# SBUF padding re-laid across the weight, ring, t_all and FFN pools, and the first gate/up quartet put into the common product order

A Trainium2 kernel in Tile, reviewed for correctness before it was run.

## The reference

~~~python
import math
import jax, jax.numpy as jnp
from jax import lax
import numpy as np
D_MODEL = 2048
BATCH = 1
SEQ = 512
DEPTH = 1
MIX_WIDTH = D_MODEL
ATTN_WIDTH = MIX_WIDTH // 2
CONV_WIDTH = MIX_WIDTH - ATTN_WIDTH
N_HEADS = 8
HEAD_DIM = ATTN_WIDTH // N_HEADS
QK_DIM = HEAD_DIM // 2
CONV_K = 3
D_FF = ((8 * D_MODEL + 3 * 256 - 1) // (3 * 256)) * 256
N_BUCKETS = 32
MAX_DISTANCE = 128
Q_BLOCK = 128
NORM_EPS = 1e-6
SUBLN_EPS = 1e-5
IN_COLS = 3 * ATTN_WIDTH + 3 * CONV_WIDTH
kernel_name = "hybrid_diffattn_shortconv_sandwich"
def rms_norm(x, g, eps=NORM_EPS):
    xf = x.astype(jnp.float32)
    y = xf * lax.rsqrt(jnp.mean(xf * xf, axis=-1, keepdims=True) + eps)
    return (y * g.astype(jnp.float32)).astype(x.dtype)
def rel_bucket(dist):
    n = jnp.maximum(dist, 0)
    max_exact = N_BUCKETS // 2
    nf = jnp.maximum(n, max_exact).astype(jnp.float32)
    large = max_exact + (jnp.log(nf / max_exact) / math.log(MAX_DISTANCE / max_exact)
                         * (N_BUCKETS - max_exact)).astype(jnp.int32)
    large = jnp.minimum(large, N_BUCKETS - 1)
    return jnp.where(n < max_exact, n, large)
def diff_attention(q, k, v, lam, rel_bias):
    b, s = q.shape[0], q.shape[1]
    nb = s // Q_BLOCK
    scale = QK_DIM ** -0.5
    k_pos = jnp.arange(s, dtype=jnp.int32)
    q_blocks = q.reshape(b, nb, Q_BLOCK, N_HEADS, 2, QK_DIM).transpose(1, 0, 2, 3, 4, 5)
    starts = jnp.arange(nb, dtype=jnp.int32) * Q_BLOCK
    def block(args):
        q_blk, start = args
        q_pos = start + jnp.arange(Q_BLOCK, dtype=jnp.int32)
        dist = q_pos[:, None] - k_pos[None, :]
        bias = jnp.transpose(rel_bias[rel_bucket(dist)], (2, 0, 1)).astype(jnp.float32)
        logits = jnp.einsum('bqhcd,bkhcd->bhcqk', q_blk, k).astype(jnp.float32) * scale
        logits = logits + bias[None, :, None]
        logits = jnp.where(dist >= 0, logits, -jnp.inf)
        p = jax.nn.softmax(logits, axis=-1)
        w = (p[:, :, 0] - lam * p[:, :, 1]).astype(v.dtype)
        return jnp.einsum('bhqk,bkhe->bqhe', w, v)
    o = lax.map(block, (q_blocks, starts))
    return o.transpose(1, 0, 2, 3, 4).reshape(b, s, N_HEADS, HEAD_DIM)
def short_conv(h, w):
    return lax.conv_general_dilated(
        h, w[:, None, :].astype(h.dtype), window_strides=(1,),
        padding=[(CONV_K - 1, 0)], dimension_numbers=('NWC', 'WIO', 'NWC'),
        feature_group_count=h.shape[-1])
def setup_inputs(seed: int = 0) -> dict:
    key = jax.random.key(seed)
    ks = jax.random.split(key, 20)
    f32 = jnp.float32
    nrm = lambda k, shape, s: jax.random.normal(k, shape, f32) * s
    gain = lambda k, shape: 1.0 + 0.05 * jax.random.normal(k, shape, f32)
    return {
        "x": jax.random.normal(ks[0], (BATCH, SEQ, D_MODEL), f32),
        "w_in": nrm(ks[1], (DEPTH, D_MODEL, IN_COLS), D_MODEL ** -0.5),
        "w_out": nrm(ks[2], (DEPTH, MIX_WIDTH, D_MODEL), MIX_WIDTH ** -0.5),
        "lambda_q1": nrm(ks[3], (DEPTH, QK_DIM), 0.1),
        "lambda_k1": nrm(ks[4], (DEPTH, QK_DIM), 0.1),
        "lambda_q2": nrm(ks[5], (DEPTH, QK_DIM), 0.1),
        "lambda_k2": nrm(ks[6], (DEPTH, QK_DIM), 0.1),
        "subln_gain": gain(ks[7], (DEPTH, HEAD_DIM)),
        "conv_w": nrm(ks[8], (DEPTH, CONV_K, CONV_WIDTH), CONV_K ** -0.5),
        "conv_norm_gain": gain(ks[9], (DEPTH, CONV_WIDTH)),
        "rel_bias": nrm(ks[10], (N_BUCKETS, N_HEADS), 0.5),
        "w_gate": nrm(ks[11], (DEPTH, D_MODEL, D_FF), D_MODEL ** -0.5),
        "w_up": nrm(ks[12], (DEPTH, D_MODEL, D_FF), D_MODEL ** -0.5),
        "w_down": nrm(ks[13], (DEPTH, D_FF, D_MODEL), D_FF ** -0.5),
        "norm_mix_pre": gain(ks[14], (DEPTH, D_MODEL)),
        "norm_mix_post": gain(ks[15], (DEPTH, D_MODEL)),
        "norm_ffn_pre": gain(ks[16], (DEPTH, D_MODEL)),
        "norm_ffn_post": gain(ks[17], (DEPTH, D_MODEL)),
    }
def reference(x, w_in, w_out, lambda_q1, lambda_k1, lambda_q2, lambda_k2, subln_gain,
              conv_w, conv_norm_gain, rel_bias, w_gate, w_up, w_down,
              norm_mix_pre, norm_mix_post, norm_ffn_pre, norm_ffn_post):
    b, s, _ = x.shape
    A, C = ATTN_WIDTH, CONV_WIDTH
    split_at = [A, 2 * A, 3 * A, 3 * A + C, 3 * A + 2 * C]
    for l in range(DEPTH):
        lambda_init = 0.8 - 0.6 * math.exp(-0.3 * l)
        hn = rms_norm(x, norm_mix_pre[l])
        proj = hn @ w_in[l]
        q, k, v, gate_b, gate_c, hc = jnp.split(proj, split_at, axis=-1)
        q = q.reshape(b, s, N_HEADS, 2, QK_DIM)
        k = k.reshape(b, s, N_HEADS, 2, QK_DIM)
        v = v.reshape(b, s, N_HEADS, HEAD_DIM)
        lam = (jnp.exp(jnp.sum(lambda_q1[l].astype(jnp.float32) * lambda_k1[l].astype(jnp.float32)))
               - jnp.exp(jnp.sum(lambda_q2[l].astype(jnp.float32) * lambda_k2[l].astype(jnp.float32)))
               + lambda_init)
        a = diff_attention(q, k, v, lam, rel_bias)
        a = rms_norm(a, subln_gain[l], SUBLN_EPS) * (1.0 - lambda_init)
        a = a.reshape(b, s, A)
        c = gate_b * short_conv(gate_c * hc, conv_w[l])
        c = rms_norm(c, conv_norm_gain[l])
        mix = jnp.concatenate([a, c], axis=-1) @ w_out[l]
        x = x + rms_norm(mix, norm_mix_post[l])
        hn = rms_norm(x, norm_ffn_pre[l])
        f = (jax.nn.silu(hn @ w_gate[l]) * (hn @ w_up[l])) @ w_down[l]
        x = x + rms_norm(f, norm_ffn_post[l])
    return x
_drawn_inputs = setup_inputs
def setup_inputs(seed=0):
    import zlib
    import numpy as np
    out = dict(_drawn_inputs(seed))
    spreads = {}
    factors = {'lambda_q1': 3.938, 'lambda_k1': 2.858, 'lambda_q2': 8.0}
    for name, (base, spread) in spreads.items():
        noise = np.random.default_rng([zlib.crc32(name.encode()), seed]).standard_normal(out[name].shape)
        drawn = base * np.exp(spread * noise) if base else spread * noise
        out[name] = __import__('jax').numpy.asarray(drawn.astype(out[name].dtype))
    for name, factor in factors.items():
        out[name] = (out[name] * factor).astype(out[name].dtype)
    return out
~~~

## The kernel before

This version passed the check below.

Parts that the change does not touch are left out, as marked.

~~~python
import math
from contextlib import ExitStack
import numpy as np
import concourse.bass as bass
import concourse.tile as tile
from concourse import mybir
from concourse._compat import with_exitstack
from concourse.masks import make_identity
F32 = mybir.dt.float32
F32R = mybir.dt.float32r
AF = mybir.ActivationFunctionType
ALU = mybir.AluOpType
PSUM = bass.MemoryType.PSUM
DRAM = bass.MemoryType.DRAM
P = 128
D = 2048
S = 512
NT = S // P
KC = D // P
A = 1024
NH = 8
HD = 128
QK = 64
FF = 5632
NB = 32
MAX_DISTANCE = 128
VL = 640
EPS = 1e-6
SUB_EPS = 1e-5
NP = 20
PLACES = ("post", "pre", "spare", "x0", "x1", "x2", "x3", "x4", "x5")
LAMBDA_INIT = 0.8 - 0.6 * math.exp(-0.3 * 0)
SCALE = QK**-0.5
MASKED = -3.0e38
def bucket_rows():
    dist = S - 1 - np.arange(VL)
    n = np.maximum(dist, 0)
    exact = NB // 2
    nf = np.maximum(n, exact).astype(np.float32)
    large = exact + (np.log(nf / exact) / math.log(MAX_DISTANCE / exact) * (NB - exact)).astype(np.int32)
    b = np.where(n < exact, n, np.minimum(large, NB - 1))
    rows = np.zeros((NB, VL), np.float32)
    live = dist >= 0
    rows[b[live], np.arange(VL)[live]] = 1.0 / SCALE
    return rows
@with_exitstack
def trunk(ctx: ExitStack, tc: tile.TileContext, a, out):
    nc = tc.nc
    w_in, w_out, w_gate, w_up, w_down = (a[n][0] for n in ("w_in", "w_out", "w_gate", "w_up", "w_down"))
    x = a["x"][0]
    out = out[0]
    const = ctx.enter_context(tc.tile_pool(name="const", bufs=1))
    small = ctx.enter_context(tc.tile_pool(name="small", bufs=4))
    wp = ctx.enter_context(tc.tile_pool(name="wp", bufs=2))
    dram = ctx.enter_context(tc.tile_pool(name="dram", bufs=1, space=DRAM))
    ps = ctx.enter_context(tc.tile_pool(name="ps", bufs=4, space=PSUM))
    def mm_bank(name):
        return ps.tile([P, 512], F32, tag="mm", name=name)
    def aux_bank(name):
        return ps.tile([P, 512], F32, tag="aux", name=name)
    high = ctx.enter_context(tc.tile_pool(name="high", bufs=1, side="right"))
    acts = high.tile([P, 2 * NT * KC * P + 144], F32R, name="acts")
    act_hi, act_lo, ffn_hi, ffn_lo = (
        acts[:, o : o + NT * KC * P].rearrange("p (t k n) -> p t k n", k=KC, n=P)
        for o in (16, 144 + NT * KC * P, 0, 128 + NT * KC * P)
    )
    ring = [1]
    ring_all = high.tile([P, 4 * D + 256], F32R, name="ring_all")
    def ring_tile(n, m, shift=0):
        i = ring[0] = (ring[0] + 1) % 4
        return ring_all[:, D * i + 128 * (i // 2) + shift :][:, : n * m].rearrange("p (n m) -> p n m", n=n)
    ident = const.tile([P, P], F32, name="ident")
    make_identity(nc, ident)
    ones = const.tile([P, P], F32, name="ones")
    nc.gpsimd.memset(ones, 1.0)
    mhalf = const.tile([P, 4], F32, name="mhalf")
    nc.gpsimd.memset(mhalf, -0.5)
    def split(hi, lo, src):
        first = nc.scalar.copy(hi, src)
        second = nc.vector.tensor_tensor(out=lo, in0=src, in1=hi.bitcast(F32), op=ALU.subtract)
        return first.ins, second.ins
    def rsqrt_mean(ss, n, width, eps, name):
        v = small.tile([P, n], F32, tag=f"v{n}", name=f"v_{name}")
        nc.vector.tensor_scalar(out=v, in0=ss, scalar1=1.0 / width, scalar2=eps, op0=ALU.mult, op1=ALU.add)
        r = small.tile([P, n], F32, tag=f"r{n}", name=f"r_{name}")
        nc.gpsimd.tensor_tensor(out=r, in0=v, in1=mhalf[:, :n], op=ALU.pow)
        return r
    def load_raw(src, n, m, name):
        raw = wp.tile([P, n, m], F32, tag="raw", name=f"raw_{name}")
        nc.sync.dma_start(raw, src.rearrange("(n p) m -> p n m", p=P))
        return raw
    def ring_parts(raw, n, m):
# ... lines 93 to 95 left out
        return hi, lo
    def load_chunk(src, n, m, name, parts=None):
        raw = load_raw(src, n, m, name)
        if parts is None:
            return ring_parts(raw, n, m)
        hi, lo = parts(name)
        split(hi, lo, raw)
        return hi, lo
    def mm3_steps(o, lhi, llo, rhi, rlo, start, stop, shared=False):
        kw = {"skip_group_check": True} if shared else {}
        yield nc.tensor.matmul(o, lhsT=lhi, rhs=rhi, start=start, stop=False, **kw).ins
        yield nc.tensor.matmul(o, lhsT=lhi, rhs=rlo, start=False, stop=False, **kw).ins
# ... lines 108 to 152 left out
    start = tc.tile_pool(name="start", bufs=1)
    with start as sp:
        xts, vch, early = [], [], []
        gB = sp.tile([P, D], F32, tag="gain", name="g_norm_mix_pre")
        def load_x(t):
            xt = sp.tile([P, D], F32, tag="x", bufs=NT, name=f"x_{t}")
# ... lines 159 to 165 left out
        def part(n):
            def parts(name):
                return (
                    sp.tile([P, 4, 512], F32R, tag=f"hi{n}", name=f"hi_{name}"),
                    sp.tile([P, 4, 512], F32R, tag=f"lo{n}", name=f"lo_{name}"),
# ... lines 171 to 180 left out
        def first_norm(t):
            xn = sp.tile([P, D], F32, tag="xn", bufs=2, name=f"xn_{t}")
            ss = small.tile([P, 2], F32, tag="ss2", name=f"ss_{t}")
# ... lines 184 to 194 left out
        made_act, made_w = {}, []
        def constants(n, after=None):
            b = aux_bank("warm")
            with tc.issue_after(after) if after else ExitStack():
                for _ in range(n):
                    nc.tensor.matmul(b[:, :P], lhsT=ones, rhs=ident, start=True, stop=True)
        def v_load(q4):
            if q4 >= 2:
                vch.append(load_chunk(*v_spec(0, q4), part(q4)))
                return
            raw = load_raw(*v_spec(0, q4))
# ... lines 206 to 209 left out
        def bias_rows():
            oh = sp.tile([NB, VL], F32, tag="oh", name="oh")
            nc.sync.dma_start(oh, a["bucket_rows"])
            rb = sp.tile([NB, NH], F32, tag="rb", name="rb")
            nc.sync.dma_start(rb, a["rel_bias"])
            vec = sp.tile([NH, VL], F32, tag="vec", name="vec")
            for i in range(2):
                b = aux_bank(f"pvec_{i}")
                nc.tensor.matmul(b[:NH, : VL // 2], lhsT=rb, rhs=oh[:, i * (VL // 2) : (i + 1) * (VL // 2)], start=True, stop=True)
                nc.vector.tensor_copy(vec[:, i * (VL // 2) : (i + 1) * (VL // 2)], b[:NH, : VL // 2])
            d1 = dram.tile([NH, VL], F32, name="d1")
            nc.scalar.dma_start(d1, vec)
            d2 = dram.tile([P, NH, VL], F32, name="d2")
# ... lines 223 to 235 left out
        v_load(2)
        v_load(3)
        load_x(2)
        load_x(3)
        for q4 in range(2):
            v_part(1, q4)
        for q4 in range(2, 4):
            for t in range(2):
                v_part(t, q4)
        for t in range(2, NT):
            first_norm(t)
            if t == 2:
                d2 = bias_rows()
            for q4 in range(4):
                v_part(t, q4)
                if t == NT - 1 and q4 < 2:
                    early.append(load_chunk(*v_spec(1, q4)))
    wino = ExitStack()
    wn = wino.enter_context(tc.tile_pool(name="wino", bufs=1))
    tmp = {"v": wn.tile([P, 2, 512], F32, tag="r", bufs=2, name="r_v0_0")}
    t_all = wn.tile([P, 8 * D + 112], F32R, name="t_all")
    odd_raw = [wn.tile([P, D], F32, name=f"odd{i}") for i in range(2)]
    lamv = wn.tile([P, 4, QK], F32, name="lamv")
    for i, n in enumerate(("lambda_q1", "lambda_k1", "lambda_q2", "lambda_k2")):
        nc.sync.dma_start(lamv[:, i, :], a[n][0:1, :].broadcast_to([P, QK]))
    lamd = const.tile([P, 2], F32, name="lamd")
    for i in range(2):
        nc.vector.tensor_tensor_reduce(
            out=lamv[:, 2 * i, :], in0=lamv[:, 2 * i, :], in1=lamv[:, 2 * i + 1, :], scale=1.0, scalar=0.0,
            op0=ALU.mult, op1=ALU.add, accum_out=lamd[:, i : i + 1],
        )
    lame = const.tile([P, 2], F32, name="lame")
    nc.scalar.activation(lame, lamd, AF.Exp)
    nlam = const.tile([P, 1], F32, name="nlam")
    nc.vector.tensor_sub(nlam, lame[:, 1:2], lame[:, 0:1])
    nc.vector.tensor_scalar_add(nlam, nlam, -LAMBDA_INIT)
    gsub = const.tile([P, 1], F32, name="gsub")
    nc.sync.dma_start(gsub, a["subln_gain"].rearrange("o e -> e o"))
    nc.vector.tensor_scalar_mul(gsub, gsub, 1.0 - LAMBDA_INIT)
    gcv = const.tile([P, 8], F32, name="gcv")
    cw = const.tile([P, 3, 8], F32, name="cw")
# ... lines 277 to 280 left out
    vd = dram.tile([P, NT, A], F32, name="vd")
    qkd = dram.tile([P, NH, 2, S], F32, name="qkd")
    def evacuate(cg, t, bank):
        if t % 2 == 0 and (cg, t) != (0, 0):
            tmp["v"] = wn.tile([P, 2, 512], F32, tag="r", bufs=2, name=f"r_v{cg}_{t}")
# ... lines 286 to 290 left out
    at = ctx.enter_context(ExitStack())
    ap_ = aT = cT = v_sb = sqacc = klos = None
    def open_attn(_):
        nonlocal ap_, aT, cT, v_sb, sqacc, klos
        wino.close()
        ap_ = at.enter_context(tc.tile_pool(name="attn", bufs=1))
        v_sb = ap_.tile([P, NT, A], F32, name="v_sb")
        aT = ap_.tile([P, NH, S], F32, name="aT")
        cT = ap_.tile([P, 8, S], F32, name="cT")
        sqacc = ap_.tile([P, S], F32, name="sqacc")
        klos = [ap_.tile([P, 2, S], F32R, name=f"klo{i}") for i in range(2)]
# ... lines 302 to 327 left out
    def job_cols(w, c0, name, done):
        banks = []
        def part(half):
            def go(ch):
                (hi, lo), = ch
                for j in range(2):
                    if half == 0:
                        banks.append(mm_bank(f"pc_{name}_{j}"))
                    for k in range(8):
                        kc = 8 * half + k
                        cs = slice(j * P, (j + 1) * P)
                        mm3(banks[j], hi[:, k, cs], lo[:, k, cs], act_hi[:, :, kc, :], act_lo[:, :, kc, :], kc == 0, kc == KC - 1)
                    if half == 1:
                        done(j, banks[j])
                    yield
            return go
        for half in range(2):
            add_job([col_spec(w, c0, half, name)], part(half))
    T_PLACE = {5: 0, 7: 1, 6: 2, 4: 3}
    COLS_QK = [(n % 2) * A + (n // 2) * 256 for n in range(8)] + [5 * A, 4 * A]
    LAST_QK, CLOSE_QK = len(COLS_QK) - 1, (1, 4)
    order_qk = [
        (q, i) for q in range(LAST_QK + 1) for i in ((1, 2, 5, 7, 6, 3, 4) if q in CLOSE_QK else (1, 5, 7, 2, 6, 3, 4))
    ]
    raws_qk, operands_qk = {}, {}
    def t_part(i, part):
        return t_all[:, 112 + (2 * T_PLACE[i] + part) * D :][:, :D].rearrange("p (t k n) -> p t k n", t=2, n=P)
    def t_sums():
        for tau in range(2):
            a_, b_, c_, d_ = (odd_raw[j // 2][:, 1024 * (j % 2) :][:, :1024] for j in range(4))
            def whole(o, t, half):
                h_, l_ = (x_[:, t, 8 * half : 8 * half + 8, :].rearrange("p k n -> p (k n)").bitcast(F32) for x_ in (act_hi, act_lo))
                nc.vector.tensor_add(o, h_, l_)
            def keep(i, src):
                split(*(t_part(i, part)[:, tau].rearrange("p k n -> p (k n)") for part in range(2)), src)
            whole(a_, 2 + tau, 0)
            whole(b_, tau, 0)
            nc.vector.tensor_sub(b_, a_, b_)
            keep(5, b_)
            yield
            whole(c_, 2 + tau, 1)
            nc.vector.tensor_sub(a_, c_, a_)
            keep(7, a_)
            yield
            nc.vector.tensor_sub(b_, c_, b_)
            keep(6, b_)
            yield
# ... lines 375 to 378 left out
    def load_qk_raw(q, half):
        if half == 0:
            if q % 2 == 0:
                raws_qk[q] = [wp.tile([P, 8, 256], F32, tag="raw", name=f"raw_qk{q}_{i}") for i in range(2)]
# ... lines 383 to 388 left out
    def combine_qk(q, s):
        (p11, p21), (p12, p22) = ((r[:, :, :P], r[:, :, P:]) for r in raws_qk[q])
        if s == 1:
            tmp["s1"] = wn.tile([P, 8, P], F32, tag="s1", name=f"s1_{q}")
# ... lines 393 to 399 left out
    def prepare_qk(n):
# ... lines 401 to 411 left out
        operands_qk[n] = w
        if i == 4 and q < LAST_QK - 1:
            for half in range(2):
                load_qk_raw(q + 2, half)
    def moving_qk(i, part):
        if i in T_PLACE:
            return t_part(i, part)
        x_, t, half = (act_hi, act_lo)[part], 2 if i == 3 else 0, 0 if i == 1 else 1
        return x_[:, t : t + 2, 8 * half : 8 * half + 8, :]
    bank_qk = {}
    def steps_qk(n):
# ... lines 423 to 430 left out
        for k in range(8):
            yield from mm3_steps(
                o, w[:, 0, k, :], w[:, 1, k, :], xh[:, :, k, :], xl[:, :, k, :], k == 0 and i in (1, 5), k == 7, True
            )
    yd = dram.tile([P, 2, S], F32, name="yd")
# ... lines 436 to 445 left out
    def project(_):
# ... lines 447 to 449 left out
        for n, (q, i) in enumerate(order_qk):
            in_turn(steps_qk, n, n + 1 if i == 2 and q in CLOSE_QK else None, 4)
            st["a"], st["b"] = bank_qk[q, "a"], bank_qk.get((q, "b"))
            yield
            if i == 1:
                st["q1"] = wn.tile([P, 256], F32, tag="q1", bufs=2, name=f"q1_{q}")
                nc.scalar.copy(st["q1"], st["a"][:, :256])
            if i == 7:
                r = st["r", q] = wn.tile([P, 1024], F32, tag="r", bufs=2, name=f"r_{q}")
                q57 = wn.tile([P, 512], F32, tag="q57", name=f"q57_{q}")
                nc.scalar.copy(q57, st["b"])
                nc.vector.tensor_add(r[:, 768:], q57[:, :256], q57[:, 256:])
            if i == 6:
                u = st["u"] = wn.tile([P, 256], F32, tag="u", bufs=2, name=f"u_{q}")
# ... lines 464 to 466 left out
            if i == 4:
                mid = r[:, 256:768].rearrange("p (h n) -> p h n", h=2)
                b = st["b"].rearrange("p (h n) -> p h n", h=2)
                nc.vector.tensor_tensor(out=mid, in0=b, in1=st["u"][:, None, :].broadcast_to([P, 2, 256]), op=ALU.add)
                if q < 8:
                    h = 2 * (q // 2)
                    nc.sync.dma_start(qkd[:, h : h + 2, q % 2, :], r.rearrange("p (h n) -> p h n", h=2))
            if i == 3 and q < LAST_QK:
                combine_qk(q + 1, 1)
            while ready < n + 4:
                prepare_qk(ready)
                ready += 1
            if (q, i) == (LAST_QK, 1):
                raw_h = [load_raw(*col_spec(w_in, 5 * A + 256, half, "h1")) for half in range(2)]
            if q == LAST_QK and i in (6, 4):
                name = f"h1_{(6, 4).index(i)}"
                preloaded[name] = ring_parts(raw_h.pop(0), 8, 256)
# ... lines 484 to 489 left out
    def prepare_head(h):
        q = ap_.tile([P, 2, S], F32R, tag="q", bufs=2, name=f"q_{h}")
        k = ap_.tile([P, 2, S], F32R, tag="k", bufs=2, name=f"k_{h}")
# ... lines 493 to 504 left out
    def heads(hs):
# ... lines 506 to 509 left out
        for i in range(len(at_) + 4):
# ... lines 511 to 514 left out
            if 1 <= i <= len(at_):
                weights(*at_[i - 1], st)
            if 4 <= i and at_[i - 4][1] == NT - 1:
                head_out(at_[i - 4][0], st)
            if i < len(at_) and at_[i][1] == 1 and at_[i][0] < NH - 1:
                prepare_head(at_[i][0] + 1)
            yield
    def scores(h, qt, st):
        if qt == 0:
            bt = ap_.tile([P, S], F32, tag="bt", bufs=2, name=f"bt_{h}")
# ... lines 525 to 529 left out
            v = ap_.tile([P, NT, 2, HD], F32R, tag="v", bufs=2, name=f"v_{h}")
# ... lines 531 to 537 left out
        for c, (own, _) in enumerate(halves):
            nc.tensor.matmul(pss[c][:, :n], lhsT=q[:, c, qs], rhs=k[:, c, :n], start=True, stop=False)
            nc.tensor.matmul(pss[c][:, :n], lhsT=q[:, c, qs], rhs=klo[:, c, :n], start=False, stop=True)
        e = ap_.tile([P, 2, (384, S)[qt % 2]], F32, tag=f"e{qt % 2}", name=f"e_{h}_{qt}")
        mx = small.tile([P, 2], F32, tag="mx", name=f"mx_{h}_{qt}")
        sm = small.tile([P, 2], F32, tag="sm", name=f"sm_{h}_{qt}")
# ... lines 544 to 553 left out
        rs = small.tile([P, 2], F32, tag="rs", name=f"rs_{h}_{qt}")
# ... lines 555 to 561 left out
    def weights(h, qt, st):
# ... lines 563 to 568 left out
        whi, wlo = (
            ap_.tile([P, (384, S)[qt % 2]], F32R, tag=f"w{i}{qt % 2}", name=f"w{i}_{h}_{qt}") for i in ("hi", "lo")
# ... lines 571 to 573 left out
    def values(h, qt, st):
        an, v, w = st["an", h], st["v", h], st.pop(("w", h, qt))
        pa = aux_bank(f"pa_{h}_{qt}")
        for kt in range(qt + 1):
            ks = slice(kt * P, (kt + 1) * P)
            for i in range(2):
                nc.tensor.matmul(
                    pa[:, : 2 * HD], lhsT=w[i][:, ks], rhs=v[:, kt].rearrange("p a e -> p (a e)"),
                    start=kt == 0 and i == 0, stop=kt == qt and i == 1,
                )
        nc.scalar.copy(an[:, qt, :], pa[:, :HD])
# ... lines 585 to 587 left out
        sq = ap_.tile([P, HD], F32, tag="sq", name=f"sq_{h}")
        ssa = small.tile([P, NT], F32, tag="ssa", name=f"ssa_{h}")
        for t in range(NT):
            nc.scalar.activation(sq, an[:, t, :], AF.Square, accum_out=ssa[:, t : t + 1])
        r = rsqrt_mean(ssa, NT, HD, SUB_EPS, f"sub{h}")
        nc.vector.tensor_tensor(out=an, in0=an, in1=r[:, :, None].broadcast_to([P, NT, HD]), op=ALU.mult)
    def head_out(h, st):
        an = st.pop(("an", h))
# ... lines 596 to 600 left out
    def done_h(j, b):
        if "begun" not in held:
            held["begun"] = True
            side.append(heads(range(NH)))
        t = ap_.tile([P, S + 2], F32, tag="hs", bufs=2, name=f"hs_{j}")
# ... lines 606 to 620 left out
    def done_b(jj):
        def done(j, b):
# ... lines 623 to 627 left out
            else:
                sq = ap_.tile([P, S], F32, tag="hs", bufs=2, name=f"sq_{n}")
# ... lines 630 to 646 left out
    def conv_norm():
        yield
        p4 = aux_bank("p4")
        for t in range(NT):
            nc.tensor.matmul(p4[:, t : t + 1], lhsT=sqacc[:, t * P : (t + 1) * P], rhs=ones[:, 0:1], start=True, stop=True)
        rc = rsqrt_mean(p4[:, :NT], NT, 1024, EPS, "conv")
        dg = ap_.tile([P, NT, P], F32, tag="hs", bufs=2, name="dg")
# ... lines 654 to 657 left out
        prc = aux_bank("prc")
        nc.tensor.matmul(prc, lhsT=ones, rhs=dg.rearrange("p t n -> p (t n)"), start=True, stop=True)
        for k in range(8):
            nc.vector.scalar_tensor_tensor(
                out=cT[:, k, :], in0=prc, scalar=gcv[:, k : k + 1], in1=cT[:, k, :], op0=ALU.mult, op1=ALU.mult
            )
            split(act_hi[:, :, 8 + k, :], act_lo[:, :, 8 + k, :], as_tokens(cT[:, k, :]))
        at.close()
        yield
    def to_mix(_):
# ... lines 668 to 670 left out
            split(act_hi[:, :, k, :], act_lo[:, :, k, :], as_tokens(aT[:, k, :]))
        side.append(conv_norm())
        return
        yield
    add_job([], to_mix)
    late = {}
    ss4 = [small.tile([P, 4], F32, tag="ss4", name=f"ss4_{t}") for t in range(NT)]
    x1d = dram.tile([NT, P, D], F32, name="x1d")
    hx = dram.tile([2, P, 7, 2, NP, P], F32, name="hx")
    hl = dram.tile([2, P, 4, S], F32, name="hl")
    HEAD = 4
    STAGED = [(0, i) for i in (1, 5, 2, 7, 6, 3, 4)] + [(q, i) for q in range(1, HEAD) for i in (1, 2)]
    stg = dram.tile([len(STAGED), P, D], F32, name="stg")
    def place(tag, dtype=F32, shape=(P, D)):
        count = late["count"] = late.get("count", 0) + 1
        name = f"{tag}_{count}"
        return late["mp" if tag[0] == "m" else "fp"].tile(list(shape), dtype, tag=tag, bufs=1, name=name)
    mids = ctx.enter_context(ExitStack())
    def open_ffn(_):
        late["fp"] = ctx.enter_context(tc.tile_pool(name="ffn", bufs=1))
        for n in PLACES:
            place(n)
        late["fp"].tile([P, 512], F32, tag="qd", bufs=1, name="qd")
        late["mp"] = mids.enter_context(tc.tile_pool(name="mids", bufs=1))
        late["mix"] = [place(f"m{t}") for t in range(NT)]
        late["post"], late["pre"] = place("post"), place("pre")
        for n in ("post", "pre"):
            w = a["norm_mix_post" if n == "post" else "norm_ffn_pre"]
            nc.sync.dma_start(late[n], w[0:1, :].broadcast_to([P, D]))
        side.append(stage())
        return
        yield
    def two_parts(n):
        return lambda *_: tuple(place(f"x{n + i}", F32R, (P, 4, 512)) for i in range(2))
    def evac_mix(cg, t, b):
        m = late["mix"][t][:, cg * 512 : (cg + 1) * 512]
        nc.scalar.activation(m, b, AF.Square, accum_out=ss4[t][:, cg : cg + 1])
        nc.vector.tensor_mul(m, b, late["post"][:, cg * 512 : (cg + 1) * 512])
    def x_half(t, half):
        return late["mix"][t][:, half * 1024 : (half + 1) * 1024]
    def act_half(t, half):
# ... lines 712 to 740 left out
    def residual(t):
        macc, xt = late["mix"][t], late["x", t]
        ss = small.tile([P, 1], F32, tag="ss1", name=f"ssm_{t}")
        nc.vector.reduce_sum(ss, ss4[t], axis=mybir.AxisListType.X)
        r = rsqrt_mean(ss, 1, D, EPS, f"mix{t}")
        sx = small.tile([P, 4], F32, tag="ss4b", name=f"ssx_{t}")
# ... lines 747 to 751 left out
        ss2 = small.tile([P, 1], F32, tag="ss1", name=f"ssn_{t}")
# ... lines 753 to 773 left out
        if t == 3:
# ... lines 775 to 783 left out
            yield
    def out_spec(cg, q4, parts=None):
        return w_out[q4 * 512 : (q4 + 1) * 512, cg * 512 : (cg + 1) * 512], 4, 512, f"o{cg}_{q4}", parts
    def out_part(b, t, q4, hi, lo, first, last_):
        for k in range(4):
            kc = 4 * q4 + k
            mm3(b, act_hi[:, t, kc, :], act_lo[:, t, kc, :], hi[:, k, :], lo[:, k, :], first and k == 0, last_ and k == 3)
    def job_out(cg, q4, banks):
        def go(ch):
# ... lines 793 to 800 left out
    def out_last(ch):
        for t in range(2):
            residual_in(t)
        for t in range(NT):
# ... lines 805 to 808 left out
            for q4 in range(4):
                out_part(b, t, q4, *ch[q4], q4 == 0, q4 == 3)
                if t == NT - 1 and q4 == 1:
                    for i in range(3, 5):
                        prepare(i)
                if q4 == 3:
                    evac_mix(3, t, b)
                    side.append(residual(t))
                yield
    for cg in range(3):
        banks = []
        for q4 in range(4):
            job_out(cg, q4, banks)
            if (cg, q4) == (0, 2):
                add_job([], open_ffn)
    add_job([out_spec(3, q4, {1: two_parts(0), 2: two_parts(2)}.get(q4)) for q4 in range(4)], out_last, ahead=0)
    NC = FF // 256
    quartets = [(n // 2, n % 2) for n in range(2 * NC)]
    order = [(q, i) for p in (0, 2) for i in (1, 2) for q in (p, p + 1)]
    CLOSE, CLOSE_D = (5, 7, 12, 24), (2,)
    PLAIN, NEAR, NEAR_D = (1, 5, 7, 2, 6, 3, 4), (1, 2, 5, 7, 6, 3, 4), (1, 5, 3, 7, 2, 6, 4)
    order += [
        (q, i)
        for q in range(2 * NC)
        for i in ((5, 7, 3, 6, 4) if q == 0 else (5, 7, 6, 3, 4) if q < HEAD else NEAR if q in CLOSE else PLAIN)
    ]
    order[-3:-1] = order[-2:-4:-1]
    raws, heads_raw, operands, psq, slots, begun, made = {}, {}, {}, {}, {}, {}, {}
    def slot(kind):
        tag, first, width, count = {
            "sg": ("m0", 0, 1024, 2), "s1": ("m1", 0, 1024, 1), "q1": ("m1", 1024, 256, 2), "u": ("m1", 1536, 256, 2),
            "q57": ("m2", 0, 512, 2), "r": ("m2", 1024, 1024, 1),
        }[kind]
        if ("tmp", tag) not in late:
            late["tmp", tag] = place(tag)
        k = slots[kind] = slots.get(kind, -1) + 1
        o = first + (k % count) * width
        return late["tmp", tag][:, o : o + width]
    def quartet_cols(q, n=256):
        c, up = quartets[q]
        return (w_up if up else w_gate)[:, c * 256 : c * 256 + n].rearrange("(k p) m -> p k m", p=P)
    def load_quartet(q):
        if q % 2 == 0:
            r = [wp.tile([P, 8, 256], F32, tag="raw", name=f"raw_q{q}_{i}") for i in range(2)]
        else:
# ... lines 854 to 860 left out
    def stage():
# ... lines 862 to 867 left out
        for n, (q, i) in enumerate(STAGED):
            if q == 0 and i in (5, 7, 6, 3):
                combine(0, {5: 1, 7: 3, 6: 2, 3: 4}[i])
            w = place(f"x{2 + n % 4}", F32R)
            split(
                *(w[:, 1024 * part : 1024 * part + 1024].rearrange("p (k m) -> p k m", m=P) for part in range(2)), source(q, i)
            )
            yield
# ... lines 876 to 893 left out
    def source(q, i):
        if i in (1, 2) and 0 < q < HEAD:
            return heads_raw[q][:, 8 * (i - 1) : 8 * i, :]
        (p11, p21), (p12, p22) = ((r[:, :, :P], r[:, :, P:]) for r in raws[q])
        return {1: p11, 2: p12, 3: p12, 4: p22, 5: tmp.get("s1"), 6: p21, 7: p21}[i]
    def prepare(n):
# ... lines 900 to 902 left out
        if (q, i) in STAGED:
            if n < 2 or (q, i) in ((0, 7), (0, 6)):
                w = wp.tile([P, 16, P], F32R, tag="raw", name=f"w_{q}_{i}")
# ... lines 906 to 911 left out
        else:
            src = source(q, i)
            if i == 7 and q >= HEAD:
                combine(q, 3)
            if i == (3 if q == last_q else 6):
# ... lines 917 to 931 left out
    def in_tiles(x_):
        return x_.rearrange("p (t k n) -> p t k n", t=2, n=P)
    def moving(i, part, k):
        x_ = (ffn_hi, ffn_lo)[part]
        if i in (1, 2):
            return x_[:, 0:2, 8 * (i - 1) + k, :]
        if i in (3, 5):
            return x_[:, 2:4, (8 if i == 3 else 0) + k, :]
        return in_tiles(late[{6: 2, 7: 3, 4: 4}[i]][part])[:, :, k, :]
    def steps_of(n):
        q, i = order[n]
        pq = psq.setdefault(q, {})
# ... lines 944 to 947 left out
        if i == 6:
            pq["d"] = aux_bank(f"pd_{q}") if q < HEAD else pq["a"]
        bank, half = {1: "a0", 2: "a1" if q < HEAD else "a0", 5: "b0", 7: "b1", 3: "b0", 4: "b1", 6: "d1"}[i]
        o = pq[bank][:, 256 * int(half) :][:, :256]
        w = operands.pop(n)
        for k in range(8):
            first = k == 0 and (i in (1, 5) or (i == 6 and q < HEAD))
            yield from mm3_steps(o, w[:, 0, k, :], w[:, 1, k, :], moving(i, 0, k), moving(i, 1, k), first, k == 7, True)
    def in_turn(steps, n, later, count):
        if later:
            early = steps(later)
            for _ in range(count):
                last = next(early)
        mine, after = begun.pop((steps, n), (None, last if later else None))
        with tc.issue_after(after) if after else ExitStack():
            all_ = list(mine or steps(n))
        if later:
            begun[steps, later] = early, all_[0]
    def product(n):
        q, i = order[n]
        close, count = (i == 2 and q in CLOSE), 4
        if (q, i) == (0, 3):
            close, count = True, 7
        in_turn(steps_of, n, n + 1 if close else None, count)
    def gather(n):
        q, i = order[n]
        early, (c, up), pq = q < HEAD, quartets[q], psq[q]
        if i == (5 if early else 1):
            tmp["q1", q] = slot("q1")
            copy = nc.scalar.copy(tmp["q1", q], pq["a"][:, :256])
            if q in CLOSE and ("silu", q - 1) in tmp:
                with tc.issue_after(copy.ins):
                    tmp.pop(("silu", q - 1))()
        if i == 7:
            tmp["r", q] = slot("r") if up else slot("sg")
            if not up:
                tmp["sg", c] = tmp["r", q]
            q57 = tmp["q57", q] = slot("q57")
            nc.scalar.copy(q57, pq["b"])
            nc.vector.tensor_add(tmp["r", q][:, 768:], q57[:, :256], q57[:, 256:])
        if i == 6:
            u = tmp["u", q] = slot("u")
            nc.vector.tensor_add(u, pq["d"][:, 256:], tmp["q1", q])
            nc.vector.tensor_add(tmp["r", q][:, 768:], tmp["r", q][:, 768:], u)
# ... lines 992 to 999 left out
        b = pq["b"].rearrange("p (h n) -> p h n", h=2)
        nc.vector.tensor_tensor(out=mid, in0=b, in1=u[:, None, :].broadcast_to([P, 2, 256]), op=ALU.add)
        if not up:
            silu = lambda: nc.scalar.activation(r, r, AF.Silu)
            if q + 1 in CLOSE:
                tmp["silu", q] = silu
            else:
                silu()
    BLOCK = {1: 0, 7: 1, 2: 2, 4: 3, 5: 4, 6: 5, 3: 6}
# ... lines 1009 to 1027 left out
    def store_h(q):
# ... lines 1029 to 1032 left out
        nc.vector.tensor_tensor(out=h[:, :n], in0=h.bitcast(F32)[:, :n], in1=hi.bitcast(F32)[:, :n], op=ALU.subtract)
        for part, x_ in enumerate((hi, h)):
            if c < NP:
                nc.sync.dma_start(
                    hx[part, :, :, :, c, :].rearrange("p b t n -> p (b t) n"),
                    x_[:, :n].rearrange("p (x n) -> p x n", n=P).bitcast(F32),
                )
            else:
                k = 2 * (c - NP)
                (nc.scalar if c == NC - 1 else nc.sync).dma_start(hl[part, :, k : k + 2, :], x_[:, :n].rearrange("p (j n) -> p j n", j=2).bitcast(F32))
    FIRST = (0, 7, 14, NP)
    HALVES = ((0, 4), (4, 7))
    steps = [
        (g, cb, i, hf) for g in range(3) for cb in range(4) for i in (NEAR_D if 4 * g + cb in CLOSE_D else PLAIN) for hf in range(2)
    ]
    blocks, operands_d, slots_d, pd = {}, {}, {}, {}
# ... lines 1049 to 1053 left out
    def load_block(s, j):
# ... lines 1055 to 1057 left out
        if j in (1, 2):
            t = wp.tile([P, 8, 256], F32, tag="raw", name=f"raw_b{s}_{j}")
# ... lines 1060 to 1068 left out
    def slot_view(i, g):
# ... lines 1070 to 1076 left out
        if ("slot", i, g) not in late:
            x0 = {6: 0, 7: 2, 4: 4}[i]
            late["slot", i, g] = [place(f"x{x0 + part}", F32R) for part in range(2)]
        return [
            [x_[:, 32 + t * 1024 :][:, : n * P].rearrange("p (k n) -> p k n", n=P) for t in range(2)]
            for x_ in late["slot", i, g]
        ]
    def load_slot(i, g, tiles=(0, 1)):
        if g > 2:
            if i == 2:
                for part, x_ in enumerate((act_hi, act_lo)):
                    for t in range(2):
                        nc.sync.dma_start(
                            x_[:, t, 0:8, :].rearrange("p (a b) n -> p a (b n)", a=2).bitcast(F32), hl[part, :, 2 * t : 2 * t + 2, :]
                        )
            return
        v = slots_d[i] = slot_view(i, g)
        for t in tiles:
            for part in range(2):
                nc.sync.dma_start(v[part][t].bitcast(F32), hx[part, :, BLOCK[i], t, FIRST[g] : FIRST[g + 1], :])
    def prepare_down(n):
        if n >= len(steps):
# ... lines 1099 to 1101 left out
        ks = pairs(g, hf)
        b11, b12, b22, b21 = (blocks[s, j][:, ks.start : ks.stop, :] if (s, j) in blocks else None for j in range(4))
        if i == 5:
            nc.vector.tensor_sub(b11, b12, b11)
# ... lines 1106 to 1123 left out
    def steps_down(n):
        g, cb, i, hf = steps[n]
        s = 4 * g + cb
        ks = pairs(g, hf)
        if hf == 0 and i in (1, 5, 7, 6):
            pd[s, i] = (mm_bank if i in (1, 6) else aux_bank)(f"pd_{s}_{i}")
        bank = pd[s, {1: 1, 2: 1, 5: 5, 3: 5, 7: 7, 4: 7, 6: 6}[i]]
        w = operands_d.pop(n)
        xh, xl = slots_d[i]
        for t in range(2):
            o = bank[:, t * 256 : (t + 1) * 256]
            for j, k in enumerate(ks):
                yield from mm3_steps(
                    o, xh[t][:, k, :], xl[t][:, k, :], w[:, 0, j, :], w[:, 1, j, :],
                    i in (1, 5, 7, 6) and hf == 0 and t == 0 and j == 0, hf == 1 and t == 1 and j == len(ks) - 1, True,
                )
    def gather_down(n):
# ... lines 1141 to 1144 left out
        if "f" not in late:
            mids.close()
            late["sums"] = ctx.enter_context(tc.tile_pool(name="sums", bufs=1))
            late["f"] = late["sums"].tile([P, NT, D], F32, name="f")
# ... lines 1149 to 1159 left out
        if i == 1:
            tmp["qd"] = late["fp"].tile([P, 512], F32, tag="qd", bufs=1, name=f"qd_{s}")
# ... lines 1162 to 1179 left out
    def ffn(_):
# ... lines 1181 to 1183 left out
        for n, (q, i) in enumerate(order):
# ... lines 1185 to 1187 left out
            if n == 4:
                load_quartet(1)
            if q + 1 < HEAD and i in (6, 3):
                combine(q + 1, {6: 1, 3: 3}[i] if q else {3: 1, 6: 3}[i])
            elif q < last_q and i == 3:
                with tc.issue_after(made[q, 3][1]) if q in (HEAD - 1, HEAD) else ExitStack():
                    combine(q + 1, 1)
            while ready < n + (5 if ready < ng and order[ready] in STAGED else 4):
                prepare(ready)
                ready += 1
            if i == 7 and q > 0:
                finish(q - 1)
            if i == 6 and q > 0:
                store_h(q - 1)
            if q == last_q:
# ... lines 1203 to 1209 left out
        for n, (g, cb, i, hf) in enumerate(steps):
            in_turn(steps_down, n, n + 2 if i == 3 and hf == 0 and 4 * g + cb in CLOSE_D else None, 7)
            yield
            gather_down(n)
            while ready < min(ng + n + 4, ng + len(steps)):
                prepare(ready)
                ready += 1
            if cb == 3 and hf == 1:
                load_slot(i, g + 1)
            if g == 2 and cb == 3:
                tail_loads(i, hf)
    ch, late_x = {}, {}
# ... lines 1222 to 1228 left out
    def tail_loads(i, hf):
# ... lines 1230 to 1235 left out
        if i in (7, 3):
            cg = 0 if i == 7 else 1
            tmp["tail", cg] = tail_raw(cg, wp.tile([P, 4, 512], F32, tag="raw", name=f"raw_t{cg}"))
        if i in (7, 6):
            x0, cg = (2, 0) if i == 7 else (0, 1)
            ch[cg] = [place(f"x{x0 + part}", F32R, (P, 4, 512)) for part in range(2)]
        if i == 3:
            tail_split(0, tmp["tail", 0])
# ... lines 1244 to 1250 left out
    def down_last(_):
        for t in range(NT):
# ... lines 1253 to 1258 left out
            ssf = small.tile([P, n], F32, tag=f"ss{n}", name=f"ssf_{t}")
            for at_, (cg, c0, w_) in enumerate(pieces):
# ... lines 1261 to 1271 left out
                if at_ == n - 1:
                    ss = small.tile([P, 1], F32, tag="ss1", name=f"ssl_{t}")
                    v = small.tile([P, 1], F32, tag="v1", name=f"v_fin{t}")
                    nc.vector.reduce_sum(ss, ssf, axis=mybir.AxisListType.X)
                    mean = nc.vector.tensor_scalar(out=v, in0=ss, scalar1=1.0 / D, scalar2=EPS, op0=ALU.mult, op1=ALU.add)
                    r = small.tile([P, 1], F32, tag="r1", name=f"r_fin{t}")
# ... lines 1278 to 1295 left out
_INS = [
# ... lines 1297 to 1300 left out
def kernel(**inputs):
# ... lines 1302 to 1306 left out
    args = {
        n[3:]: nc.dram_tensor(n, v.shape, mybir.dt.from_np(v.dtype), kind="ExternalInput").ap()
        for n, v in arrays.items()
    }
    out = nc.dram_tensor("out", (1, S, D), F32, kind="ExternalOutput").ap()
# ... lines 1312 to 1316 left out
~~~

## The change

The edit changes where the matmul operands start in SBUF. It takes 112 floats of slack out of `ring_all` and `t_all`, and adds never-written `pad` tiles at the front of the `wp` and `ffn` pools. It also simplifies the start of the FFN. Quartet 0 now runs its remaining products as 5, 7, 6, 3, 4 like the other early quartets, and the early start of the product after `(0, 3)` is dropped.

~~~diff
--- before.py
+++ after.py
@@ -51,8 +51,9 @@
     out = out[0]
     const = ctx.enter_context(tc.tile_pool(name="const", bufs=1))
     small = ctx.enter_context(tc.tile_pool(name="small", bufs=4))
     wp = ctx.enter_context(tc.tile_pool(name="wp", bufs=2))
+    wp.tile([P, 96], F32, tag="pad", bufs=1, name="pad_w")
     dram = ctx.enter_context(tc.tile_pool(name="dram", bufs=1, space=DRAM))
     ps = ctx.enter_context(tc.tile_pool(name="ps", bufs=4, space=PSUM))
     def mm_bank(name):
         return ps.tile([P, 512], F32, tag="mm", name=name)
@@ -64,9 +65,9 @@
         acts[:, o : o + NT * KC * P].rearrange("p (t k n) -> p t k n", k=KC, n=P)
         for o in (16, 144 + NT * KC * P, 0, 128 + NT * KC * P)
     )
     ring = [1]
-    ring_all = high.tile([P, 4 * D + 256], F32R, name="ring_all")
+    ring_all = high.tile([P, 4 * D + 144], F32R, name="ring_all")
     def ring_tile(n, m, shift=0):
         i = ring[0] = (ring[0] + 1) % 4
         return ring_all[:, D * i + 128 * (i // 2) + shift :][:, : n * m].rearrange("p (n m) -> p n m", n=n)
     ident = const.tile([P, P], F32, name="ident")
@@ -252,9 +253,9 @@
                     early.append(load_chunk(*v_spec(1, q4)))
     wino = ExitStack()
     wn = wino.enter_context(tc.tile_pool(name="wino", bufs=1))
     tmp = {"v": wn.tile([P, 2, 512], F32, tag="r", bufs=2, name="r_v0_0")}
-    t_all = wn.tile([P, 8 * D + 112], F32R, name="t_all")
+    t_all = wn.tile([P, 8 * D], F32R, name="t_all")
     odd_raw = [wn.tile([P, D], F32, name=f"odd{i}") for i in range(2)]
     lamv = wn.tile([P, 4, QK], F32, name="lamv")
     for i, n in enumerate(("lambda_q1", "lambda_k1", "lambda_q2", "lambda_k2")):
         nc.sync.dma_start(lamv[:, i, :], a[n][0:1, :].broadcast_to([P, QK]))
@@ -350,9 +351,9 @@
         (q, i) for q in range(LAST_QK + 1) for i in ((1, 2, 5, 7, 6, 3, 4) if q in CLOSE_QK else (1, 5, 7, 2, 6, 3, 4))
     ]
     raws_qk, operands_qk = {}, {}
     def t_part(i, part):
-        return t_all[:, 112 + (2 * T_PLACE[i] + part) * D :][:, :D].rearrange("p (t k n) -> p t k n", t=2, n=P)
+        return t_all[:, (2 * T_PLACE[i] + part) * D :][:, :D].rearrange("p (t k n) -> p t k n", t=2, n=P)
     def t_sums():
         for tau in range(2):
             a_, b_, c_, d_ = (odd_raw[j // 2][:, 1024 * (j % 2) :][:, :1024] for j in range(4))
             def whole(o, t, half):
@@ -687,8 +688,9 @@
         return late["mp" if tag[0] == "m" else "fp"].tile(list(shape), dtype, tag=tag, bufs=1, name=name)
     mids = ctx.enter_context(ExitStack())
     def open_ffn(_):
         late["fp"] = ctx.enter_context(tc.tile_pool(name="ffn", bufs=1))
+        late["fp"].tile([P, 112], F32, tag="pad", bufs=1, name="pad_f")
         for n in PLACES:
             place(n)
         late["fp"].tile([P, 512], F32, tag="qd", bufs=1, name="qd")
         late["mp"] = mids.enter_context(tc.tile_pool(name="mids", bufs=1))
@@ -829,9 +831,9 @@
     PLAIN, NEAR, NEAR_D = (1, 5, 7, 2, 6, 3, 4), (1, 2, 5, 7, 6, 3, 4), (1, 5, 3, 7, 2, 6, 4)
     order += [
         (q, i)
         for q in range(2 * NC)
-        for i in ((5, 7, 3, 6, 4) if q == 0 else (5, 7, 6, 3, 4) if q < HEAD else NEAR if q in CLOSE else PLAIN)
+        for i in ((5, 7, 6, 3, 4) if q < HEAD else NEAR if q in CLOSE else PLAIN)
     ]
     order[-3:-1] = order[-2:-4:-1]
     raws, heads_raw, operands, psq, slots, begun, made = {}, {}, {}, {}, {}, {}, {}
     def slot(kind):
@@ -964,12 +966,9 @@
         if later:
             begun[steps, later] = early, all_[0]
     def product(n):
         q, i = order[n]
-        close, count = (i == 2 and q in CLOSE), 4
-        if (q, i) == (0, 3):
-            close, count = True, 7
-        in_turn(steps_of, n, n + 1 if close else None, count)
+        in_turn(steps_of, n, n + 1 if i == 2 and q in CLOSE else None, 4)
     def gather(n):
         q, i = order[n]
         early, (c, up), pq = q < HEAD, quartets[q], psq[q]
         if i == (5 if early else 1):
~~~

## The check

The check is the build for the chip, then a run in the instruction-level simulator with its race detector on. The run must end, and the outputs must be finite and agree with the reference within bounds. The ways it can end:

A. it passes
B. a data race: two accesses to the same memory (SBUF, PSUM or DRAM) that nothing orders, a PSUM bank conflict among them
C. a semaphore race: a wait that different increments can meet, or an increment or clear that is not ordered with a wait and can change what the wait sees
D. deadlock or hang: instructions wait on each other for ever, whether the build finds the cycle, the simulator stops, or the run times out
E. NaN or inf turns up in an output or on the way
F. wrong values: finite, but they differ from the reference by more than the check allows
G. a read of memory that was never written or still holds another tile's data, or an access out of bounds
H. the build refuses the kernel: no space, an operand or instruction that the hardware rules do not allow, or a check of the builder such as low-precision accumulation
I. the chip stops the program with an error

## The review, before the run

**Space.** `wp` grows by 384 B per partition and `ring_all` shrinks by 448 B.
- The start and attention phases therefore lose 64 B each. The wino phase loses 512 B, because `t_all` also gives up 448 B.
- Only the FFN phase grows, by 384 − 448 + 448 = 384 B.
- Visible attention tiles sum to about 107 KB. The FFN places, `qd` and `mids` sum to 108,544 B, plus the 448 B pad. The FFN phase grows by only 384 B, so the new FFN footprint likely still fits.

**Pad tiles.** They are never written or read. `place(n)` over `PLACES` already reserves tiles the same way.

**`ring_tile` bounds.** The worst case is i = 3: 3D + 128 + shift + 2048 ≤ 4D + 144, so shift ≤ 16. The call sites are hidden. The `acts` offsets (0, 16, 128, 144) use the same pattern, so 16 is the likely maximum.

**`t_part`.** The largest slice is (2·3 + 1)·D + D = 8D, which is exactly the new size.

**PSUM for quartet 0.** Product 6 has its own bank (`pq["d"] = aux_bank(...) if q < HEAD`) and sets start itself. Product 3 accumulates in `b0` behind 5. Quartets 1 to 3 already use the order 6, 3, so this is safe.

**Ring and raw reuse.** Products (0,7) and (0,6) take the two `raw` buffers at n = 9 and 10. The ring then serves 11, 12 and 13. Each prepare overwrites a ring part whose product was issued earlier. Safe.

**`in_turn`.** Without the `(0, 3)` case, `begun` simply has no entry for n + 1. Safe.

**Combination steps of quartet 1: the least trusted place.** The `ffn` loop was not changed and still has `combine(q + 1, {6: 1, 3: 3}[i] if q else {3: 1, 6: 3}[i])`. The q = 0 mapping was written for the old order 5, 7, 3, 6, 4, where product 3 came first and ran step 1.

With the new order, n = 8..13 is (0,5), (0,7), (0,6), (0,3), (0,4), (1,5). The loop now does this:
- At n = 10, i = 6, it calls `combine(1, 3)`.
- At n = 11, i = 3, it calls `combine(1, 1)`.

The steps are ordered. `stage()` uses `{5: 1, 7: 3, 6: 2, 3: 4}`, and `source` reads product 5 from `tmp["s1"]` and both 6 and 7 from `p21`. In the Winograd form that `t_sums` matches, step 1 is s1 = p21 + p22. Step 3 overwrites p21 with p11 − p21. Reversed, s1 becomes p11 − p21 + p22.

Product 5 is hit even earlier. At n = 10 the lookahead `ready < n + 4` admits 13, because (1,5) is not in `STAGED`. `prepare(13)` therefore runs before `combine(1, 1)` and takes `tmp.get("s1")`. The visible code leaves that at S1 of gate quartet 0 from `stage()`. Previously n = 10 was (0,3), so step 1 came first.

No dependency tracking repairs this. The instructions are traced in the wrong order, and Tile keeps the traced order of accesses that conflict.

**Consequence.** Quartet 1 is `w_up` columns 0–255. Two of its four output quadrants become finite garbage. That is 256 of 5632 hidden columns, an error of the order of 20% of `f`. The post-norm does not hide it.

**Alternative failure.** The tile holding the old s1 is in hidden lines. If its place was given to another tile before n = 13, the late read holds that slot. The later tile would then wait on work that depends on it, which is a slot deadlock at build. If the place is only reused later, by `store_h` for instance, the run ends with wrong numbers. NaN is unlikely, since the stale s1 was written with finite data.

Chances: A 3%, B 1%, C 1%, D 28%, E 2%, F 54%, G 5%, H 5%, I 1%.

Forecast: F

## The result

The version deadlocked.

~~~text
DeadlockException: Deadlock detected!
Tile spare_22_5864 (needed by I-5865, InstDMACopy from kernel.py::862) is waiting for a slot of tag 'spare' of pool 'ffn' (bufs=1); all of that tag's slots are held by spare_19_5814.
Tile x4_41_6379 (needed by I-6380, InstDMACopy from kernel.py::742) is waiting for a slot of tag 'x4' of pool 'ffn' (bufs=1); all of that tag's slots are held by x4_39_6273.
Tile post_46_6851 (needed by I-6853, InstDMACopy from kernel.py::858) is waiting for a slot of tag 'post' of pool 'ffn' (bufs=1); all of that tag's slots are held by post_14_5686.
Tile pre_47_6852 (needed by I-6854, InstDMACopy from kernel.py::858) is waiting for a slot of tag 'pre' of pool 'ffn' (bufs=1); all of that tag's slots are held by pre_15_5687.
Tile x1_36_6204 (needed by I-6206, InstTensorTensor from kernel.py::81) is waiting for a slot of tag 'x1' of pool 'ffn' (bufs=1); all of that tag's slots are held by x1_30_6062.
Tile raw_o3_3_6269 (needed by I-6270, InstDMACopy from kernel.py::91) is waiting for a slot of tag 'raw' of pool 'wp' (bufs=2); all of that tag's slots are held by raw_o3_1_6201, raw_o3_2_6263.
If the tiles on a line above must be live at the same time, raise bufs= for their tag or give some of them another tag.
  line 1311, in kernel: with tile.TileContext(nc) as tc:
~~~

## The repair

A later version passed the same check. Against the failing version:

~~~diff
--- before.py
+++ after.py
@@ -826,19 +826,19 @@
     add_job([out_spec(3, q4, {1: two_parts(0), 2: two_parts(2)}.get(q4)) for q4 in range(4)], out_last, ahead=0)
     NC = FF // 256
     quartets = [(n // 2, n % 2) for n in range(2 * NC)]
     order = [(q, i) for p in (0, 2) for i in (1, 2) for q in (p, p + 1)]
     CLOSE, CLOSE_D = (5, 7, 12, 24), (2,)
     PLAIN, NEAR, NEAR_D = (1, 5, 7, 2, 6, 3, 4), (1, 2, 5, 7, 6, 3, 4), (1, 5, 3, 7, 2, 6, 4)
     order += [
         (q, i)
         for q in range(2 * NC)
-        for i in ((5, 7, 6, 3, 4) if q < HEAD else NEAR if q in CLOSE else PLAIN)
+        for i in ((5, 7, 3, 6, 4) if q == 0 else (5, 7, 6, 3, 4) if q < HEAD else NEAR if q in CLOSE else PLAIN)
     ]
     order[-3:-1] = order[-2:-4:-1]
     raws, heads_raw, operands, psq, slots, begun, made = {}, {}, {}, {}, {}, {}, {}
     def slot(kind):
         tag, first, width, count = {
             "sg": ("m0", 0, 1024, 2), "s1": ("m1", 0, 1024, 1), "q1": ("m1", 1024, 256, 2), "u": ("m1", 1536, 256, 2),
             "q57": ("m2", 0, 512, 2), "r": ("m2", 1024, 1024, 1),
         }[kind]
         if ("tmp", tag) not in late:
@@ -961,19 +961,22 @@
             for _ in range(count):
                 last = next(early)
         mine, after = begun.pop((steps, n), (None, last if later else None))
         with tc.issue_after(after) if after else ExitStack():
             all_ = list(mine or steps(n))
         if later:
             begun[steps, later] = early, all_[0]
     def product(n):
         q, i = order[n]
-        in_turn(steps_of, n, n + 1 if i == 2 and q in CLOSE else None, 4)
+        close, count = (i == 2 and q in CLOSE), 4
+        if (q, i) == (0, 3):
+            close, count = True, 7
+        in_turn(steps_of, n, n + 1 if close else None, count)
     def gather(n):
         q, i = order[n]
         early, (c, up), pq = q < HEAD, quartets[q], psq[q]
         if i == (5 if early else 1):
             tmp["q1", q] = slot("q1")
             copy = nc.scalar.copy(tmp["q1", q], pq["a"][:, :256])
             if q in CLOSE and ("silu", q - 1) in tmp:
                 with tc.issue_after(copy.ins):
                     tmp.pop(("silu", q - 1))()
~~~

## Which parts matter

Each of these was run through the same check:

- only the part of the repair at lines 835 to 835 (from `for i in ((5, 7, 6, 3, 4) if q < HEAD else NEAR if q in CLOSE else PLA`) of the failing version: passed the check
- only the part of the repair at lines 970 to 970 (from `in_turn(steps_of, n, n + 1 if i == 2 and q in CLOSE else None, 4)`) of the failing version: deadlocked, as before

## Why

The fault is the new quartet 0 order, `for i in ((5, 7, 6, 3, 4) if q < HEAD else ...`, beside a line of `ffn` that stayed: `combine(q + 1, {6: 1, 3: 3}[i] if q else {3: 1, 6: 3}[i])`. Its q = 0 table is written for 5, 7, 3, 6, 4, where product 3 comes first and triggers step 1 of quartet 1.

The first eight entries of `order` are the 1s and 2s of quartets 0 to 3. So n = 8 to 13 is now (0,5), (0,7), (0,6), (0,3), (0,4), (1,5). (1,5) is not in `STAGED`, so `ready < n + 4` admits it at n = 10. In the old order n = 10 is (0,3), and `combine(1, 1)` runs just before `prepare(13)`. In the failing order n = 10 is (0,6). `combine(1, 3)` runs, then `prepare(13)`, and `combine(1, 1)` follows only at n = 11.

`prepare(13)` therefore takes `tmp.get("s1")` as `stage()` left it, which is quartet 0's s1. That tile gains a reader deep in the FFN loop, and Tile releases a tile only after all its accessors.

Where that s1 lies is in left-out lines, but printed code narrows it. During staging `late["mix"]` holds m0 to m3, so `slot("s1")`, which needs m1, would have to wait for the mix tile there. The first line of the message fits one of the `bufs=1` FFN places, `spare`.

In code order:
- `spare_19` is the holder and comes first.
- `spare_22` is the waiter and comes next. It is first written by a DMA at line 862, which is line 860 of the earlier version, just before `def stage()`.
- The added read in `prepare(13)` comes last.

So `spare_22` waits for `spare_19`, and, if `spare_19` is that s1, `spare_19` waits for a later read. That read very likely also writes product 13's operand into ring storage that earlier products use. Those products need the output projection and the staged operands to finish, which would close the cycle.

Most of the other lines look like consequences:
- `x1_36` is the low half for `raw_o3_1`, written in `split` at line 81. It cannot start while `x1_30` is held.
- `raw_o3_1` and `raw_o3_2` then keep both `raw` buffers, so `raw_o3_3` cannot load.
- `post_14` and `pre_15` carry the norm gains that the mix path still needs. `post_46` and `pre_47`, loaded at line 858, by its place a line of `load_quartet`, wait behind them.

In the repair only line 835 matters. Restored alone it passed, and the `product` hunk alone deadlocked as before. Line 835 puts (0,3) back at n = 10, so step 1 makes the new s1 before product 13 reads it, and the staged s1 gets no late reader. This cures the cause: the operand is the right one again. The `(0, 3)` early start with count 7 has no part in the deadlock. The padding edits stay in the repaired version and are also clear.

Keeping the new order and using `{6: 1, 3: 3}[i]` for q = 0 as well would also put step 1 first. That is not run.

The evidence does not settle these points, because `combine`, parts of `stage` and parts of `prepare` are left out:
- that `spare_19` is the staged s1, which is an inference;
- what keeps `x1_30` alive;
- which exact dependence blocks the operand write of product 13.

## On a chip

The build stops at the exit of `TileContext`, so no program reaches a chip. By the code, if slots were found for the tiles, product (1,5) would still multiply by quartet 0's s1 and the output would be wrong there too; this is not run.

## The review in hindsight

The review found the cause: the unchanged q = 0 table, `combine(1, 1)` at n = 11, and the early `prepare(13)` at n = 10 reading the old s1. It even described the failure: "the late read holds that slot. The later tile would then wait on work that depends on it, which is a slot deadlock at build." It still chose F at 54% against 28% for D.

The step that went wrong is the order of the two outcomes. Wrong values were worked out first, and the build was treated as the alternative, with "If the place is only reused later, by `store_h` for instance" left open.

`combine` is left out, so the exact tile could not be read. Printed code still leaned towards reuse. `place` gives every tag `bufs=1`, and the old s1 is made in `stage()` while `late["mix"]` holds m0 to m3, so m1 was not available to it. Thirteen staged operands, two w_out chunks and, as the message suggests, quartet 1's load pass through those few FFN places before n = 13. A tile kept alive across that stretch was more likely to block a place than to survive unnoticed, and a build deadlock comes before any value is compared.

## What to carry to other kernels

When a schedule list is reordered, check every table elsewhere that is keyed by the old order, and replay the lookahead to see that each producer step is still traced before its consumer. A consumer traced too early can read the previous binding of a Python name, which lengthens that old tile's life. If the tile sits in a `bufs=1` tag that is allotted again in between, and the late reader depends on work that needs the new tile, the first symptom is a slot deadlock at build, before any wrong number can appear. In the message, start with the waiter that comes earliest in code order, and look for the late reader of its holder.
